# Repacing of the tensor engine's instruction stream in the windowed-attention phase: score matmuls, attention transposes and the projection tiles that fill between them

A Trainium2 kernel in Tile, reviewed for correctness before it was run.

## The reference

~~~python
import jax, jax.numpy as jnp
from jax import lax
import numpy as np
D_MODEL = 1024
BATCH = 1
SEQ = 2048
DEPTH = 1
GRID_W = 64
HEAD_DIM = 64
A_HEADS = D_MODEL // (2 * HEAD_DIM)
A_KV_HEADS = A_HEADS // 4
A_WINDOW = 128
A_BLOCK = 128
B_HEADS = D_MODEL // (2 * HEAD_DIM)
B_KH_MAX = 8
B_KW = 16
D_FF = 4 * D_MODEL
EPS = 1e-6
A_WIDTH = A_HEADS * HEAD_DIM
A_KV_WIDTH = A_KV_HEADS * HEAD_DIM
B_WIDTH = B_HEADS * HEAD_DIM
IN_WIDTH = A_WIDTH + 2 * A_KV_WIDTH + 3 * B_WIDTH + 2 * D_MODEL
kernel_name = "hybrid_window_gqa_natten_gated_encoder"
def rms_norm(x, g):
    xf = x.astype(jnp.float32)
    var = jnp.mean(xf * xf, axis=-1, keepdims=True)
    return (xf * lax.rsqrt(var + EPS)).astype(x.dtype) * g
def alibi_slopes(n):
    return 2.0 ** (-8.0 * jnp.arange(1, n + 1, dtype=jnp.float32) / n)
def windowed_gqa(q, k, v, sink):
    b, s, _, d = q.shape
    nb = s // A_BLOCK
    grp = A_HEADS // A_KV_HEADS
    qb = q.reshape(b, nb, A_BLOCK, A_KV_HEADS, grp, d)
    pad = ((0, 0), (A_BLOCK, A_BLOCK), (0, 0), (0, 0))
    kp = jnp.pad(k, pad)
    vp = jnp.pad(v, pad)
    slopes = alibi_slopes(A_HEADS).reshape(A_KV_HEADS, grp)
    sink_f = sink.astype(jnp.float32).reshape(A_KV_HEADS, grp)
    scale = d ** -0.5
    def block(i):
        qi = qb[:, i]
        ki = lax.dynamic_slice_in_dim(kp, i * A_BLOCK, 3 * A_BLOCK, axis=1)
        vi = lax.dynamic_slice_in_dim(vp, i * A_BLOCK, 3 * A_BLOCK, axis=1)
        q_pos = i * A_BLOCK + jnp.arange(A_BLOCK)
        k_pos = (i - 1) * A_BLOCK + jnp.arange(3 * A_BLOCK)
        dist = jnp.abs(q_pos[:, None] - k_pos[None, :])
        valid = (dist <= A_WINDOW) & (k_pos[None, :] >= 0) & (k_pos[None, :] < s)
        sc = jnp.einsum('bqkgd,bskd->bkgqs', qi, ki).astype(jnp.float32) * scale
        sc = sc - slopes[:, :, None, None] * dist.astype(jnp.float32)
        sc = jnp.where(valid, sc, -jnp.inf)
        sink_col = jnp.broadcast_to(sink_f[None, :, :, None, None], sc.shape[:-1] + (1,))
        p = jax.nn.softmax(jnp.concatenate([sc, sink_col], axis=-1), axis=-1)[..., :-1]
        return jnp.einsum('bkgqs,bskd->bqkgd', p.astype(v.dtype), vi)
    out = lax.map(block, jnp.arange(nb))
    return jnp.moveaxis(out, 0, 1).reshape(b, s, A_WIDTH)
def neighborhood_attn(q, k, v, rpb):
    b, s, h, d = q.shape
    rows = s // GRID_W
    kh = min(B_KH_MAX, rows)
    qg = q.reshape(b, rows, GRID_W, h, d)
    kg = k.reshape(b, rows, GRID_W, h, d)
    vg = v.reshape(b, rows, GRID_W, h, d)
    cols = jnp.arange(GRID_W)
    col_start = jnp.clip(cols - B_KW // 2, 0, GRID_W - B_KW)
    col_idx = col_start[:, None] + jnp.arange(B_KW)[None, :]
    dc = col_idx - cols[:, None] + (B_KW - 1)
    rpb_f = rpb.astype(jnp.float32)
    scale = d ** -0.5
    def row(r):
        r0 = jnp.clip(r - kh // 2, 0, rows - kh)
        kr = lax.dynamic_slice_in_dim(kg, r0, kh, axis=1)
        vr = lax.dynamic_slice_in_dim(vg, r0, kh, axis=1)
        kn = kr[:, :, col_idx]
        vn = vr[:, :, col_idx]
        qr = lax.dynamic_index_in_dim(qg, r, axis=1, keepdims=False)
        sc = jnp.einsum('bchd,brckhd->bhcrk', qr, kn).astype(jnp.float32) * scale
        dr = r0 + jnp.arange(kh) - r + (B_KH_MAX - 1)
        bias = rpb_f[:, dr[:, None, None], dc[None, :, :]]
        sc = sc + jnp.transpose(bias, (0, 2, 1, 3))[None]
        p = jax.nn.softmax(sc.reshape(b, h, GRID_W, kh * B_KW), axis=-1)
        p = p.reshape(b, h, GRID_W, kh, B_KW).astype(v.dtype)
        return jnp.einsum('bhcrk,brckhd->bchd', p, vn)
    out = lax.map(row, jnp.arange(rows))
    return jnp.moveaxis(out, 0, 1).reshape(b, s, B_WIDTH)
def setup_inputs(seed: int = 0) -> dict:
    key = jax.random.key(seed)
    ks = jax.random.split(key, 14)
    f32 = jnp.float32
    def nrm(k, shape, scale):
        return jax.random.normal(k, shape, f32) * scale
    return {
        "x": nrm(ks[0], (BATCH, SEQ, D_MODEL), 1.0),
        "norm_mix": 1.0 + nrm(ks[1], (DEPTH, D_MODEL), 0.02),
        "w_in": nrm(ks[2], (DEPTH, D_MODEL, IN_WIDTH), D_MODEL ** -0.5),
        "b_gate": nrm(ks[3], (DEPTH, 2 * D_MODEL), 0.01),
        "sink": nrm(ks[4], (DEPTH, A_HEADS), 0.5),
        "rpb": nrm(ks[5], (DEPTH, B_HEADS, 2 * B_KH_MAX - 1, 2 * B_KW - 1), 0.1),
        "w_proj_a": nrm(ks[6], (DEPTH, A_WIDTH, D_MODEL), A_WIDTH ** -0.5),
        "w_proj_b": nrm(ks[7], (DEPTH, B_WIDTH, D_MODEL), B_WIDTH ** -0.5),
        "w_out": nrm(ks[8], (DEPTH, D_MODEL, D_MODEL), D_MODEL ** -0.5),
        "norm_mlp": 1.0 + nrm(ks[9], (DEPTH, D_MODEL), 0.02),
        "w_up": nrm(ks[10], (DEPTH, D_MODEL, D_FF), D_MODEL ** -0.5),
        "w_down": nrm(ks[11], (DEPTH, D_FF, D_MODEL), D_FF ** -0.5),
        "norm_final": 1.0 + nrm(ks[12], (D_MODEL,), 0.02),
    }
def reference(x, norm_mix, w_in, b_gate, sink, rpb, w_proj_a, w_proj_b, w_out,
              norm_mlp, w_up, w_down, norm_final):
    b, s, _ = x.shape
    sizes = [A_WIDTH, A_KV_WIDTH, A_KV_WIDTH, B_WIDTH, B_WIDTH, B_WIDTH, D_MODEL, D_MODEL]
    offsets = [int(o) for o in np.cumsum(sizes)[:-1]]
    for l in range(DEPTH):
        h = rms_norm(x, norm_mix[l])
        z = h @ w_in[l]
        q_a, k_a, v_a, q_b, k_b, v_b, g_a, g_b = jnp.split(z, offsets, axis=-1)
        y_a = windowed_gqa(q_a.reshape(b, s, A_HEADS, HEAD_DIM),
                           k_a.reshape(b, s, A_KV_HEADS, HEAD_DIM),
                           v_a.reshape(b, s, A_KV_HEADS, HEAD_DIM), sink[l])
        y_b = neighborhood_attn(q_b.reshape(b, s, B_HEADS, HEAD_DIM),
                                k_b.reshape(b, s, B_HEADS, HEAD_DIM),
                                v_b.reshape(b, s, B_HEADS, HEAD_DIM), rpb[l])
        gates = jax.nn.sigmoid((jnp.concatenate([g_a, g_b], axis=-1) + b_gate[l])
                               .astype(jnp.float32)).astype(x.dtype)
        merged = (gates[..., :D_MODEL] * (y_a @ w_proj_a[l])
                  + gates[..., D_MODEL:] * (y_b @ w_proj_b[l]))
        x = x + merged @ w_out[l]
        h2 = rms_norm(x, norm_mlp[l])
        x = x + jnp.square(jax.nn.relu(h2 @ w_up[l])) @ w_down[l]
    return rms_norm(x, norm_final)
_drawn_inputs = setup_inputs
def setup_inputs(seed=0):
    import zlib
    import numpy as np
    out = dict(_drawn_inputs(seed))
    spreads = {}
    factors = {'norm_mix': 8.0,
     'b_gate': 39.19,
     'sink': 8.0,
     'rpb': 6.998,
     'norm_mlp': 9.203,
     'norm_final': 8.252}
    for name, (base, spread) in spreads.items():
        noise = np.random.default_rng([zlib.crc32(name.encode()), seed]).standard_normal(out[name].shape)
        drawn = base * np.exp(spread * noise) if base else spread * noise
        out[name] = __import__('jax').numpy.asarray(drawn.astype(out[name].dtype))
    for name, factor in factors.items():
        out[name] = (out[name] * factor).astype(out[name].dtype)
    return out
~~~

## The kernel before

This version passed the check below.

Parts that the change does not touch are left out, as marked.

~~~python
from contextlib import ExitStack, nullcontext
import concourse.bass as bass
import concourse.tile as tile
from concourse import mybir
from concourse.masks import make_identity
from concourse._compat import with_exitstack
F32 = mybir.dt.float32
F32R = mybir.dt.float32r
AF = mybir.ActivationFunctionType
ALU = mybir.AluOpType
PSUM = bass.MemoryType.PSUM
DRAM = bass.MemoryType.DRAM
D = 1024
S = 2048
HD = 64
AH = 8
BH = 8
FF = 4096
EPS = 1e-6
P = 128
KC = D // P
NB = 4
BT = 512
ROWS = 32
GW = 64
NEG = -1.0e30
A_Q = 32
A_K = A_Q + 256
O_QA, O_KA, O_VA, O_QB, O_KB, O_VB, O_GA, O_GB = 0, 512, 640, 768, 1280, 1792, 2304, 3328
B_R0 = [0, 4, 12, 20]
B_NR = [12, 16, 16, 12]
B_C0 = [0, 8, 24, 40]
B_W = [24, 32, 32, 24]
B_USE = [(0, 1), (0, 2), (0, 2), (1, 2), (1, 2), (2, 2), (2, 2), (3, 1)]
T_ROWS = 26
T_RO = 12
T_COFF = [8, 8, 8, 15]
T_W = [24, 32, 32, 24]
JT = [0, 1, 1, 2]
IT = [0, 1, 1, 2]
# ... lines 41 to 76 left out
def encoder_layer(ctx, tc, x, norm_mix, w_in, b_gate, sink, rpb, w_pa, w_pb, w_out,
                  norm_mlp, w_up, w_down, norm_final, dist_a, mask_b, out):
    nc = tc.nc
    V, A, G, PE, SY = nc.vector, nc.scalar, nc.gpsimd, nc.tensor, nc.sync
    def pool(name, side=None, space=None, stack=None):
# ... lines 82 to 86 left out
        return (stack or ctx).enter_context(tc.tile_pool(name=name, bufs=1, **kw))
# ... lines 88 to 94 left out
    def psum(tag, bufs):
        n_ps[0] += 1
        return pps[tag].tile([P, 512], F32, tag=tag, bufs=bufs, name=f"{tag}_{n_ps[0]}")
    n_t = [0]
    def T(pl, shape, dt, tag, bufs):
        n_t[0] += 1
        pl = pl[tag] if isinstance(pl, dict) else pl
        return pl.tile(shape, dt, tag=tag, bufs=bufs, name=f"{tag}_{n_t[0]}")
    ident = cp.tile([P, P], F32, name="ident")
    make_identity(nc, ident)
    g_mix = cp.tile([P, KC], F32, name="g_mix")
    bg = cp.tile([P, 24], F32, name="bg")
    sink_t = cp.tile([P, AH], F32, name="sink_t")
    power = cr.tile([P, 1], F32, name="power")
    G.memset(power, -0.5)
    warm = cp.tile([P, 1], F32, name="warm")
# ... lines 111 to 117 left out
    qs_a = [[dp.tile([P, 4, 8, P], F32, name=f"qs_a{g}{m}") for m in range(2)] for g in range(2)]
    ks_a = [dp.tile([2, P, S // 2], F32, name=f"ks_a{m}") for m in range(2)]
    vs_a = [dp.tile([2, P, 8, P], F32, name=f"vs_a{m}") for m in range(2)]
    qs_b = [dp.tile([2, P, 4, 4, P], F32, name=f"qs_b{t}") for t in range(4)]
    ks_b = [dp.tile([2, P, S], F32, name=f"ks_b{t}") for t in range(4)]
    vs_b = [dp.tile([4 * GW, 4, 512], F32, name=f"vs_b{t}") for t in range(4)]
    h1d = [dp.tile([D, BT], F32, name=f"h1d{b}") for b in range(2)]
    zg = [[dp.tile([2, D, BT], F32, name=f"zg{b}")] for b in range(NB)]
    y_a = [dp.tile([256, S], F32, name=f"y_a{g}") for g in range(2)]
    y_b = [dp.tile([P, S], F32, name=f"y_b{t}") for t in range(4)]
    x2d = [dp.tile([BT, D], F32, name=f"x2d{b}") for b in range(NB)]
    tabs = [dp.tile([BH, T_ROWS * w], F32, name=f"tab{n}") for n, w in enumerate((24, 32, 24))]
# ... lines 130 to 132 left out
    def flush(keep=0, queue=A):
        while len(pending) > keep:
            queue.dma_start(*pending.pop(0))
    def split_weights(raw, hl, eng):
# ... lines 137 to 140 left out
    def load_slice(parts):
        raw = T(wp, [P, KC, P], F32, "raw", 3)
        at = 0
        for ap, n in parts:
# ... lines 145 to 147 left out
    def split_slice(raw, eng=None):
        hl = T(wp, [P, 2, KC, P], F32R, "whl", 2)
        split_weights(raw, hl, eng or G)
        return hl
    def cols(w, c, n=P):
        return w[:, c : c + n]
    def mm3(ps, lh, ll, rh, rl, first, last):
        PE.matmul(ps, lh, rh, start=first, stop=False)
        PE.matmul(ps, lh, rl, start=False, stop=False)
        return PE.matmul(ps, ll, rh, start=False, stop=last).ins
    def feature_tile(ps, hl, pages):
        for _ in feature_steps(ps, hl, pages):
            pass
    issued = [None]
    def feature_steps(ps, hl, pages):
        hi, lo = pages
        for k in range(KC):
            issued[0] = mm3(ps, hl[:, 0, k, :], hl[:, 1, k, :], hi[k // 4][:, k % 4, :], lo[k // 4][:, k % 4, :],
                            k == 0, k == KC - 1)
            if k < KC - 1:
                yield "step"
    last_dma = [None]
    def load_tile(pl, tag, bufs, rows):
        t = T(pl, [P, D], F32, tag, bufs)
        last_dma[0] = SY.dma_start(t, rows).ins
        return t
    def rstd_shared(pl, t):
# ... lines 175 to 183 left out
        return r
    def rstd_of(pl, t, jp=None, mean=False):
        st = T(pl, [P, 4], F32, "st", 4)
        junk = T(pl if jp is None else jp, [P, 512], F32, "junk", 1)
# ... lines 188 to 194 left out
        return r
    def normalised(pl, tiles, jp=None, by_scalar=False):
        for t in tiles:
            if by_scalar:
# ... lines 199 to 222 left out
    def turned(ps, tiles, k):
        for t in range(4):
            PE.transpose(ps[:, t * P : (t + 1) * P], tiles[t][:, k * P : (k + 1) * P], ident)
    def add(eng, out, a, b, op=ALU.add):
        return eng.tensor_tensor(out=out, in0=a, in1=b, op=op).ins
    casts, copied = [], [None]
    def split(src, hi, lo, eng):
        casts.append(A.copy(hi, src).ins)
        return eng.tensor_tensor(out=lo, in0=src, in1=hi.bitcast(F32), op=ALU.subtract).ins
    def mm3s(ps, lh, ll, rh, rl, first, last):
        PE.matmul(ps, lh, rh, start=first, stop=False, skip_group_check=True)
        PE.matmul(ps, lh, rl, start=False, stop=False, skip_group_check=True)
        PE.matmul(ps, ll, rh, start=False, stop=last, skip_group_check=True)
    def halves(t):
        return t[:, 0:2], t[:, 2:4]
# ... lines 238 to 240 left out
    PAGE = [P, 4, BT]
# ... lines 242 to 249 left out
    def zbank(pl, bufs=1):
        n_ps[0] += 1
        return pl.tile([P, 512], F32, tag="b", bufs=bufs, name=f"zb_{n_ps[0]}")
# ... lines 253 to 271 left out
    def x_tiles(pl, b, bufs):
        out = []
        for t in range(4):
            xt = T(pl, [P, D], F32, "xin", bufs) if t < bufs else in_v2[0]()
            if b > 1:
                for a in range(4):
                    r = b * BT + a * P + t * 32
                    SY.dma_start(xt[32 * a : 32 * a + 32], xf[r : r + 32])
            else:
                r = b * BT + t * P
                last_dma[0] = SY.dma_start(xt, xf[r : r + P]).ins
            out.append(xt)
        return out
    ORDER = (1, 2, 5, 6, 7, 4, 3)
    def in_weights(c, w):
        return [row_half(c, w, p) for p in range(2)]
    def left_parts(src, w, eng):
        hl = in_whl()[:, :, :, 0:w]
        last_part[0] = split(src, hl[:, 0], hl[:, 1], eng)
        return hl
    last_part, last_low = [None], [None]
    def in_left(ws, w, skip=(), behind=None):
        a11, a21 = ws[0][:, :, 0:w], ws[0][:, :, w : 2 * w]
        a12, a22 = ws[1][:, :, 0:w], ws[1][:, :, w : 2 * w]
        def parts(src, eng):
            return left_parts(src, w, eng)
        s1, s2 = None, None
        for n in ORDER:
            if n in skip:
                continue
            with tc.issue_after(behind[0]) if behind else nullcontext():
                if n == 5:
                    s1 = in_sum()[:, :, 0:w]
                    add(V, s1, a21, a22)
                elif n == 6:
                    add(V, a21, a11, a21, ALU.subtract)
                    s2 = in_sum()[:, :, 0:w]
                    add(V, s2, a22, a21, ALU.subtract)
                elif n == 3:
                    add(V, a12, a12, s2, ALU.subtract)
            yield parts({1: a11, 2: a12, 5: s1, 6: s2, 7: a21, 4: a22, 3: a12}[n], V)
    def v_parts(col, b, vt, p2, v2):
        for t in range(4):
            PE.transpose(p2[:, t * P : (t + 1) * P], vt[:, t * P : (t + 1) * P], ident)
        if col == O_VA:
            vv = v2.rearrange("p (e t z d) -> p e t z d", e=2, t=4, z=2)
            p2v = p2.rearrange("p (t e d) -> p e t d", t=4, e=2)
            dst = vs_a[b // 2].rearrange("e p c d -> p e (c d)")[:, :, b % 2 * BT : (b % 2 + 1) * BT]
            out = [(dst, v2.rearrange("p (e d) -> p e d", e=2))]
        else:
            vv = v2.rearrange("p (r e c z d) -> p r e c z d", r=2, e=2, c=2, z=2)
            p2v = p2.rearrange("p (c r e d) -> p r e c d", c=2, r=2, e=2)
            dst = vs_b[(col - O_VB) // P].rearrange("(x r s) b f -> x r s b f", r=2, s=2)
            out = [(dst[:, :, i, b], v2[i * GW : (i + 1) * GW].rearrange("p (r f) -> p r f", r=2)) for i in range(2)]
        z = 3 if col == O_VA else 4
        hi, lo = (vv[(slice(None),) * z + (n,)] for n in range(2))
        A.copy(hi.bitcast(F32R), p2v)
        V.tensor_tensor(out=lo.bitcast(F32R), in0=p2v, in1=hi, op=ALU.subtract)
        return out
    def qk_parts(col, b, src, t2):
        th, tl = t2[:, 0], t2[:, 1]
        if O_QB <= col < O_VB:
            if col < O_KB:
                pv = src.rearrange("p (r j c) -> p j r c", r=8, j=4)
                hv, hr, lr = (flipped(t) for t in (th, th.bitcast(F32R), tl.bitcast(F32R)))
            else:
                pv = src.rearrange("p (q r x) -> p q r x", q=2, r=4)
                hv, hr, lr = (t.rearrange("p (q x r) -> p q r x", q=2, r=4)
                              for t in (th, th.bitcast(F32R), tl.bitcast(F32R)))
            A.copy(hr, pv)
            V.tensor_tensor(out=lr, in0=pv, in1=hv, op=ALU.subtract)
        else:
            scale = 1.0 if col == O_KA else 0.125
            A.activation(th.bitcast(F32R), src, AF.Copy, scale=scale)
            last_low[0] = V.scalar_tensor_tensor(out=tl.bitcast(F32R), in0=src, scalar=scale, in1=th,
                                                 op0=ALU.mult, op1=ALU.subtract).ins
        parts = [(e, t2[e * 64 : e * 64 + 64]) for e in range(2)]
        if col < O_KA:
            dst, h = qs_a[col // 256][b // 2], col // P % 2 * 2
            dst = dst.rearrange("(z p) h i q -> p z h (i q)", z=2)
            return [(dst[:, :, h + e, b % 2 * BT : (b % 2 + 1) * BT], t) for e, t in parts]
        if O_QB <= col < O_KB:
            dst = qs_b[(col - O_QB) // P]
# ... lines 355 to 374 left out
    def in_quad(c, w, lf, right, ybanks=ypool, zbanks=zpool):
        na = w // P
        x, y, z = [None] * 2, [None] * 2, [None] * 2
        c1, u2, c22 = [None] * 2, [None] * 2, [None] * 2
        for n in ORDER:
            hl, (rh, rl) = next(lf), right[n]
            for a in range(na):
# ... lines 382 to 392 left out
                if n == 1:
                    c1[a] = in_c()
                    copied[0] = A.copy(c1[a], ps).ins
                elif n == 2:
                    in_result(first, 0, ps, True)
                elif n == 6:
                    u2[a] = in_c()
                    add(V, u2[a], ps, c1[a])
                elif n == 7:
                    c22[a] = in_c()
                    add(V, c22[a], ps, c1[a])
                    add(V, c22[a], z[a], c22[a])
                    in_result(second, 1, c22[a], False)
                elif n == 4:
                    add(V, c1[a], ps, c1[a])
                    in_result(second, 0, c1[a], False)
                elif n == 3:
                    add(V, u2[a], ps, u2[a])
                    in_result(first, 1, u2[a], False)
            yield
    def scaled(out, ps, k):
        A.activation(out, ps, AF.Copy, scale=g_mix[:, k : k + 1])
# ... lines 415 to 417 left out
    QUADS = [(O_KA, P), (O_QA, 256), (O_QB, 256), (O_KB, 256), (O_VB, 256)]
# ... lines 419 to 423 left out
    tiles = [x_tiles(xp, 0, 8), None]
    with nc.allow_non_contiguous_dma(reason="small per-feature vectors"):
        SY.dma_start(g_mix, norm_mix[0].rearrange("(k p) -> p k", p=P))
    ws0 = [row_half(*QUADS[0], p) for p in range(2)]
    ws1 = [row_half(*QUADS[1], 0)]
    tiles[1] = x_tiles(xp, 1, 8)
    ws1.append(row_half(*QUADS[1], 1))
    with tc.issue_after(last_dma[0]), nc.allow_non_contiguous_dma(reason="small per-feature vectors"):
        SY.dma_start(bg[:, 0:16], b_gate[0].rearrange("(k p) -> p k", p=P))
        SY.dma_start(sink_t, bcast(sink[0], AH))
# ... lines 434 to 436 left out
    tbanks = [(tpool, 2), (zpool[0], 1), (tpool, 2), (zpool[1], 1), (ypool[0], 1), (ypool[1], 1)]
    for k in range(KC):
        ps = zbank(*tbanks[k % 6])
        turned(ps, tiles[0], k)
        h, l = (t[:, k % 4] for t in right[1 + k // 4])
        scaled(h, ps, k)
        last_low[0] = scaled_less(l, ps, k, h.bitcast(F32)).ins
    sums0, sums1 = [last_low[0]], [None]
    t1, t3 = in_raw(), in_raw()
    quad0 = in_quad(*QUADS[0], in_left(ws0, P, behind=sums0), right, xpool[1:], xpool[:1])
    quad1 = in_quad(*QUADS[1], in_left(ws1, 256, behind=sums1), right)
    next(quad0)
    next(quad0)
# ... lines 450 to 455 left out
    def operands2():
        while True:
            yield ops2.pop(0)
    quad2 = in_quad(*QUADS[2], operands2(), right)
    for p in range(2):
# ... lines 461 to 464 left out
        if p == 0:
            with tc.issue_after(last_part[0]):
                for o, h, l in zip(halves(t1), *map(halves, right[1])):
                    add(V, o, h.bitcast(F32), l.bitcast(F32))
# ... lines 469 to 471 left out
    def page_parts(n, t, eng):
        for s, h, l in zip(halves(t), *map(halves, right[n])):
            split(s, h, l, eng)
    for k in range(KC):
        ps = zbank(*tbanks[k % 6])
        turned(ps, tiles[1], k)
# ... lines 478 to 512 left out
    def bias_tables():
        rp = rpb[0]
        for n, (w, lo_rel) in enumerate(((24, -8), (32, -8), (24, -15))):
# ... lines 516 to 522 left out
            SY.dma_start(tabs[n], tb)
    for q in range(2, len(QUADS)):
        if q == 5:
            s_v.close()
# ... lines 527 to 531 left out
        lf = list(in_left(ws, 256, (1, 2) if q == 2 else ()))
        if q + 1 < len(QUADS):
            ws = in_weights(*QUADS[q + 1])
        if q in (5, 6):
# ... lines 536 to 540 left out
        for n, _ in enumerate(quad2 if q == 2 else in_quad(*QUADS[q], iter(lf), right)):
            if q == 6 and n == 0:
                for t, behind in zip(xt, 2 * [copied[0]] + 2 * [casts[4]]):
                    with tc.issue_after(behind):
                        normalised(xp, [t], Junk(), by_scalar=True)
            if q in (5, 6) and 2 <= n < 6:
# ... lines 547 to 559 left out
    def h_pages(b):
        hi, lo = [], []
        for p in range(2):
            h, l = (T(hpl[2 * (b - 2) + p], PAGE, F32R, "hT", 2) for _ in range(2))
            for n, (hh, ll) in enumerate(zip(halves(h), halves(l))):
                raw = T(wp, [P, KC, P], F32, "raw", 3).rearrange("p (k a) c -> p k (a c)", k=2)
                r = p * BT + n * 256
                SY.dma_start(raw, h1d[b - 2][r : r + 256, :].rearrange("(k p) t -> p k t", p=P))
                for k in range(2):
                    gain = g_mix[:, p * 4 + n * 2 + k : p * 4 + n * 2 + k + 1]
                    A.activation(hh[:, k], raw[:, k], AF.Copy, scale=gain)
                    V.scalar_tensor_tensor(out=ll[:, k], in0=raw[:, k], scalar=gain, in1=hh[:, k].bitcast(F32),
                                           op0=ALU.mult, op1=ALU.subtract)
            hi.append(h)
            lo.append(l)
        hp[b] = hi, lo
    h_pages(2)
    def qk_tile(col, scale, tiled=False):
        raw = load_slice([(cols(w_in[0], col), KC)])
        yield
        hl = split_slice(raw, V if col == O_KA else G)
        yield
        for b in (2, 3):
            ps = psum("mm", 2)
            yield from feature_steps(ps, hl, hp[b])
            out = qk_parts(col, b, ps, T(wp, [P, 2, BT], F32, "z", 3))
            for dst, t in out:
                SY.dma_start(dst, t)
            yield
    def v_tile(col):
        raw = load_slice([(cols(w_in[0], col), KC)])
        yield
        hl = split_slice(raw, V if col == O_VA else G)
        yield
        for b in (2, 3):
            ps = psum("mm", 2)
            yield from feature_steps(ps, hl, hp[b])
            vt = T(wp, [P, 2, BT], F32, "z", 3)[:, 0]
            A.copy(vt, ps)
            out = v_parts(col, b, vt, psum("mm", 2), T(wp, [P, 2, BT], F32, "z", 3).rearrange("p a b -> p (a b)"))
            for dst, t in out:
                SY.dma_start(dst, t)
            yield
    bias_a = [None] * 2
    head_of = T(ap_, [P, 4], F32, "byhead", 1)
    slope, sink_p = head_of[:, 0:2], head_of[:, 2:4]
    for h in range(4):
        at = slice(h * A_Q, (h + 1) * A_Q)
        for g in range(2):
            G.memset(slope[at, g : g + 1], 2.0 ** -(4 * g + h + 1))
        G.tensor_copy(out=sink_p[at], in_=sink_t[at].rearrange("p (g h) -> p g h", g=2)[:, :, h])
    def make_bias_a(g):
        t = T(ap_, [P, A_K], F32, f"biasa{g}", 1)
        SY.dma_start(t, dist_a)
        G.tensor_scalar(t, t, slope[:, g : g + 1], 1.0, ALU.mult, ALU.mult)
        bias_a[g] = t
    done, began, shares = [], [], []
    kas = [T(ap_, [P, 2, S], F32R, f"ka{g}", 1) for g in range(2)]
    vas = [T(ap_, [P, 16, P], F32R, f"va{g}", 1) for g in range(2)]
    sas = [T(ap_, [P, 4, 384], F32, "sa", 4) for _ in range(4)]
    for t in sas:
        for u in range(4):
            for lo, hi in ((0, u * A_Q), (u * A_Q + A_K, 384)):
                if lo < hi:
                    G.memset(t[:, u, lo:hi], 0.0)
    def load_kv(g, m, behind=None):
        k, kd = kas[g][:, :, m * (S // 2) : (m + 1) * (S // 2)], ks_a[m][g]
        with tc.issue_after(behind) if behind else nullcontext():
            SY.dma_start(k[:, 0].bitcast(F32), kd)
            SY.dma_start(k[0:64, 1].bitcast(F32), kd[64:128])
            SY.dma_start(k[64:128, 1].bitcast(F32), kd[0:64])
            SY.dma_start(vas[g][:, 8 * m : 8 * m + 8].bitcast(F32), vs_a[m][g])
    def in_turn():
        return tc.issue_after(issued[0]) if issued[0] else nullcontext()
    class Unit:
        def __init__(self, g, i):
            self.g, self.i = g, i
            self.c0, self.c1 = (1 if i == 0 else 0), (2 if i == 15 else 3)
            self.span = [(max(u * A_Q, self.c0 * P), min(u * A_Q + A_K, self.c1 * P)) for u in range(4)]
        def load(self):
            self.by_head = T(ap_, [P, 4, P], F32, "qraw", 3)
            self.s = sas[len(began) % 4]
            began.append(SY.dma_start(self.by_head, qs_a[self.g][self.i // 8][:, :, self.i % 8]).ins)
        def order(self):
            self.q = T(ap_, [P, 4, 4, A_Q], F32R, "qa", 2)
            G.tensor_copy(out=self.q.rearrange("p u h q -> p h u q"),
                          in_=self.by_head.rearrange("p h (u q) -> p h u q", u=4))
        def score(self, u, forced=True):
            g, s = self.g, self.s
            if u == 0:
                if bias_a[g] is None:
                    with tc.issue_after(shares[2]):
                        make_bias_a(g)
                self.st = T(ap_, [P, 8, 4], F32, "sta", 8)
# ... lines 654 to 658 left out
            ps = psum("s", 3)
            with in_turn() if forced else nullcontext():
                for z in range(2):
                    ins = PE.matmul(ps[:, :n], self.q[:, u].rearrange("p h q -> p (h q)"), kas[g][:, z, base + lo : base + hi],
                                    start=z == 0, stop=z == 1).ins
            if forced:
                issued[0] = ins
            V.tensor_tensor_reduce(out=s[:, u, lo:hi], in0=ps[:, :n], in1=bias_a[g][:, lo - u * A_Q : hi - u * A_Q],
                                   scale=1.0, scalar=sink_g, op0=ALU.add, op1=ALU.max, accum_out=mx[:, u : u + 1])
# ... lines 668 to 675 left out
            for u, (lo, hi) in enumerate(self.span):
                share = G.tensor_scalar(s[:, u, lo:hi], s[:, u, lo:hi], ri[:, u : u + 1], 1.0, ALU.mult, ALU.mult)
            shares.append(share.ins)
        def turn(self, c):
            pt = psum("pt", 2)
            with in_turn():
                for u in range(4):
                    ins = PE.transpose(pt[:, u * P : (u + 1) * P], self.s[:, u, c * P : (c + 1) * P], ident).ins
            issued[0] = ins
            ph = T(ap_, [P, 512], F32R, "ph", 3)
            pl = T(ap_, [P, 512], F32R, "pl", 3)
# ... lines 687 to 689 left out
        def product(self, c, ph, pl):
            g, i, c0, c1 = self.g, self.i, self.c0, self.c1
            v = vas[g]
            if c == c0:
                self.po = psum("av", 1)
            po = self.po
            with in_turn():
                PE.matmul(po, v[:, i - 1 + c, :], ph, start=c == c0, stop=False)
                issued[0] = PE.matmul(po, v[:, i - 1 + c, :], pl, start=False, stop=c == c1 - 1).ins
            if c < c1 - 1:
                return
            t = T(ap_, [64, 512], F32, "ya", 2)
# ... lines 702 to 708 left out
    def chain(gens):
        for k, g in enumerate(gens):
            if k + 2 < len(gens):
                next(gens[k + 2])
            if 0 < k < len(gens) - 1:
                next(gens[k + 1])
            yield from g
    def drive(units, live, last, ahead=2):
        for u in units:
            next(u)
            live.append(u)
            if len(live) > ahead:
                next(live.pop(0), None)
        while last and live:
            next(live.pop(0), None)
    def paced(filler, pieces, total, lag):
        for n in pieces:
            at = min(n * 32 // total - lag, 31)
            with tc.issue_after(done[at]) if at >= 0 else nullcontext():
                piece(filler)
    def piece(filler):
        while next(filler, None):
            pass
    def gate_tile(f, blocks):
        raw = load_slice([(cols(w_in[0], O_GA + f * P), KC)])
        yield
        hl = split_slice(raw)
        yield
        for b in blocks:
            ps = psum("mm", 2)
            yield from feature_steps(ps, hl, hp[b])
            z = T(wp, [P, 2, BT], F32, "z", 3)[:, 0]
            A.copy(z, ps)
            A.dma_start(zg[b][0][f // 8, (f % 8) * P : (f % 8 + 1) * P, :], z)
            yield
    dense = [qk_tile(O_KA, 1.0), v_tile(O_VA)]
    dense += [qk_tile(O_QA + t * P, 0.125) for t in range(4)]
    for t in range(4):
        dense.append(qk_tile(O_KB + t * P, 0.125))
        dense.append(qk_tile(O_QB + t * P, 1.0, tiled=True))
        dense.append(v_tile(O_VB + t * P))
    dense += [gate_tile(f, (2, 3)) for f in range(16)]
    for n in (0, 0, 1):
        next(dense[n])
    h_pages(3)
    next(dense[1])
    fill = chain(dense)
    make_bias_a(1)
    for g in (1, 0):
        load_kv(g, 0)
    units = [Unit(g, i) for g in (1, 0) for i in range(7)] + [Unit(g, i) for g in range(2) for i in range(7, 16)]
    AHEAD, FIRST, PLAIN = 3, 20, 24 * KC
    def prepare(n):
        if n + 2 < len(units):
            units[n + 2].load()
        if n + 1 < len(units):
            units[n + 1].order()
    units[0].load()
    units[1].load()
    units[0].order()
    for n in range(AHEAD):
        prepare(n)
        for u in range(4):
            units[n].score(u, False)
    given = 0
    def plain(upto):
        nonlocal given
        while given < upto:
            with in_turn():
                next(fill)
            given += 1
    plain(FIRST)
    chunks = [(n, c) for n, x in enumerate(units) for c in range(x.c0, x.c1)]
    behind = []
    for at, (n, c) in enumerate(chunks):
        x = units[n]
        if c == x.c0:
            if n == 9:
                flush(queue=SY)
                for g in range(2):
                    load_kv(g, 1, began[8 + 3 * g])
            if n + AHEAD < len(units):
                prepare(n + AHEAD)
        behind.append((x, c, *x.turn(c)))
        if n + AHEAD < len(units):
            for u in {0: (0, 1), 1: (2, 3)}[c - x.c0] if x.c1 - x.c0 == 2 else {0: (0,), 1: (1, 2), 2: (3,)}[c]:
                units[n + AHEAD].score(u)
        plain(FIRST + (at + 1) * (PLAIN - FIRST) // len(chunks))
        if len(behind) > 1:
            y, *z = behind.pop(0)
            y.product(*z)
    y, *z = behind.pop(0)
    y.product(*z)
    live = []
    issued[0] = None
    del done[:]
    flush(queue=SY)
    s_a.close()
    s_b = ExitStack()
    bp = pools(s_b, "right", ("masks", "kb0", "qb0", "braw0", "biass0", "stb", "biass1", "qb1", "qb2", "biasl", "braw1", "kb1"), "b")
    bp.update(pools(s_b, "left", ("sb0", "sb1", "sb2", "vb0", "vb1", "vb2", "phb", "plb", "yb"), "b"))
    boff, bstart, btotal = bias_layout()
    last_exp, last_parts, n_raw, n_short = [None], [None], [0], [0]
    yb = T(bp, [P, BT], F32, "yb", 1)
    masks = T(bp, [P, btotal], F32, "masks", 1)
    with tc.issue_after(began[20]):
        SY.dma_start(masks, mask_b)
    jstart = {0: bstart[0], 1: bstart[2], 2: bstart[4]}
    def make_bias_b(h, jt):
        j = (0, 1, 3)[jt]
        w = B_W[j]
        t = T(bp, [P, 1280 if jt == 1 else 1024], F32, "biasl" if jt == 1 else f"biass{n_short[0] % 2}", 1)[:, : 40 * w]
        n_short[0] += jt != 1
        raw = T(bp, [P, 512], F32, f"braw{(n_raw[0] + 1) % 2 if n_raw[0] > 1 else 0}", 1)[:, : 16 * w]
        n_raw[0] += 1
        first = h * T_ROWS * w + (T_RO - 11) * w + (B_C0[j] - 16 * j - 15 + T_COFF[j])
        src = bass.AP(tabs[jt].tensor, tabs[jt].offset + first, [[w, 8], [1, 16], [1, 16 * w]])
        with tc.issue_after(began[20]):
            SY.dma_start(raw, src)
        for i in (0, 1, 3):
            n = B_NR[i] * w
            o = boff[(jt, IT[i])]
            at = (B_R0[i] - 8 * i + 4) * w
            out, mask, rows = t[:, o : o + n], masks[:, jstart[jt] + o : jstart[jt] + o + n], raw[:, at : at + n]
            G.tensor_tensor(out=out.rearrange("p (q x r) -> p q x r", x=w, r=4),
                            in0=rows.rearrange("p (q r x) -> p q x r", x=w, r=4),
                            in1=mask.rearrange("p (q x r) -> p q x r", x=w, r=4), op=ALU.add)
# ... lines 836 to 843 left out
    def attn_b(n_u, h, j, k, bias):
# ... lines 845 to 848 left out
        SY.dma_start(q.bitcast(F32), qs_b[t][e][:, :, j])
        yield
        v = T(bp, [P, 8, P], F32R, f"vb{n_u % 3}", 1)
        SY.dma_start(v[: 4 * w].rearrange("p (b c) d -> p b (c d)", b=4).bitcast(F32),
# ... lines 853 to 857 left out
        for i in range(4):
            n = B_NR[i] * w
            ps = psum("s", 3)
            for z in range(2):
                PE.matmul(ps[:, :n], q[:, i, :],
                          kv[:, z, B_R0[i] // 4 : (B_R0[i] + B_NR[i]) // 4, 4 * B_C0[j] : 4 * (B_C0[j] + w)],
                          start=z == 0, stop=z == 1)
# ... lines 865 to 870 left out
        for i in range(4):
            n = B_NR[i] * w
            last_exp[0] = A.activation(s[i][:, :n], s[i][:, :n], AF.Exp, bias=nm[:, i : i + 1], scale=0.125,
                                       accum_out=sm[:, i : i + 1]).ins
        V.reciprocal(ri, sm)
        for i in range(4):
            n = B_NR[i] * w
            G.tensor_scalar(s[i][:, :n], s[i][:, :n], ri[:, i : i + 1], 1.0, ALU.mult, ALU.mult)
        yield
        flush(queue=SY)
        po = psum("av", 1)
        first = True
        for pair in range(4):
            pt = psum("pt", 2)
            at, pieces = 0, []
            for c in (2 * pair, 2 * pair + 1):
                i0, ni = B_USE[c]
                for i in range(i0, i0 + ni):
                    rr = (4 * c - B_R0[i]) * w
                    PE.transpose(pt[:kp, at + (i - i0) * P : at + (i - i0 + 1) * P], s[i][:, rr : rr + kp], ident)
                pieces.append((c, i0, ni, at))
                at += ni * P
            ph = T(bp, [P, 512], F32R, "phb", 3)
            pl = T(bp, [P, 512], F32R, "plb", 3)
            last_parts[0] = (A.copy(ph[:kp, :at], pt[:kp, :at]).ins,
                             V.tensor_tensor(out=pl[:kp, :at], in0=pt[:kp, :at], in1=ph[:kp, :at].bitcast(F32),
                                             op=ALU.subtract).ins)
            if pair == 0:
                pieces.reverse()
            for c, i0, ni, o in pieces:
                for z, src in enumerate((ph, pl)):
                    last = PE.matmul(po[:, i0 * P : (i0 + ni) * P], v[:kp, c, :],
                              src[:kp, o : o + ni * P], start=first, stop=(c == 7 and z == 1),
                              skip_group_check=True).ins
                    first = False
        done.append(last)
        at = n_u % 2 * 64
# ... lines 908 to 912 left out
    def all_b():
        for h in range(BH):
            k = load_k(h)
            for n, j in enumerate((0, 3, 1, 2) if h == 0 else range(4)):
# ... lines 917 to 919 left out
                next(u)
                yield u
    def ahead_of(units, n):
        ready = []
        for u in units:
            ready.append(u)
            if len(ready) > n:
                yield ready.pop(0)
        yield from ready
    units = ahead_of(all_b(), 1)
    drive((next(units) for _ in range(15)), live, False)
    paced(fill, range(20), 38, 4)
    flush(queue=SY)
    drive(units, live, True)
    flush(queue=SY)
    s_b.close()
    s_pg = ExitStack()
    p4 = pools(s_pg, "right", ("page", "yraw", "z", "ht"), "m")
    def load_y(b):
        yh, yl = [], []
        for n in range(2):
            h = T(p4, [P, 4, BT], F32R, "page", 4)
            l = T(p4, [P, 4, BT], F32R, "page", 4)
            for c in range(4):
                raw = T(p4, [P, BT], F32, "yraw", 6)
                src = (y_a[c // 2][(c % 2) * P : (c % 2 + 1) * P] if n == 0 else y_b[c])[:, b * BT : (b + 1) * BT]
                last_dma[0] = SY.dma_start(raw, src).ins
                hc, lc = h[:, c], l[:, c]
                if n == 1:
                    raw = flipped(raw)
                    hc, lc = (t.rearrange("p (r j c) -> p j r c", r=8, j=4) for t in (hc, lc))
                with ExitStack() as behind:
                    if b == 0:
                        for ins in last_parts[0]:
                            behind.enter_context(tc.issue_after(ins))
                    A.copy(hc, raw)
                    V.tensor_tensor(out=lc, in0=raw, in1=hc.bitcast(F32), op=ALU.subtract)
# ... lines 957 to 960 left out
    first_load = last_dma[0]
    paced(fill, range(20, 44), 38, 4)
    s_h.close()
    h2d = [dp.tile([D, BT], F32, name=f"h2d{b}") for b in range(NB)]
# ... lines 965 to 969 left out
    g_mlp = g_mix
    with nc.allow_non_contiguous_dma(reason="small per-feature vectors"):
        SY.dma_start(g_mlp, norm_mlp[0].rearrange("(k p) -> p k", p=P))
    class Unused:
# ... lines 974 to 987 left out
    def bank():
        n_b[0] += 1
        return pms[(n_b[0] - 1) % 8].tile([P, 512], F32, tag="b", bufs=1, name=f"b_{n_b[0]}")
    ats = [None] + [[dp.tile([P, 2, BT], F32, name=f"at{n}_{k}") for k in range(16)] for n in range(1, 8)]
# ... lines 992 to 1007 left out
    def up_weights(q):
# ... lines 1009 to 1013 left out
        return ws
    def up_left(ws, behind=None):
        a11, a21 = ws[0][:, :, 0:256], ws[0][:, :, 256:512]
        a12, a22 = ws[1][:, :, 0:256], ws[1][:, :, 256:512]
        out = {}
        def parts(src, eng):
            hl = up_whl()
            split(src, hl[:, 0], hl[:, 1], eng)
            return hl
        with tc.issue_after(behind) if behind else nullcontext():
            out[1] = parts(a11, V)
        s1 = up_rings["S"]()
        with tc.issue_after(behind) if behind else nullcontext():
            add(V, s1, a21, a22)
        out[5] = parts(s1, V)
# ... lines 1029 to 1038 left out
    h2s_d = {n: dp.tile([BT, BT], F32, name=f"h2sum{n}") for n in (5, 6, 7, 4)}
    h2p_d = {n: [dp.tile([BT, BT], F32, name=f"h2part{n}{z}") for z in range(2)] for n in (1, 5)}
    stored = [None]
    def parts_ahead(n):
        src = h2d[2] if n == 1 else h2s_d[n]
        for k in range(4):
            lo, hi = up_rings["chunk"](), up_rings["chunk"]()
            with tc.issue_after(stored[0]) if k == 0 and stored[0] else nullcontext():
                SY.dma_start(lo, src[k * P : (k + 1) * P, :])
            yield
# ... lines 1049 to 1306 left out
    X, Y, Z, W = ([r() for _ in range(8)] for r in rows)
# ... lines 1308 to 1444 left out
_INS = ["x", "norm_mix", "w_in", "b_gate", "sink", "rpb", "w_proj_a", "w_proj_b", "w_out",
        "norm_mlp", "w_up", "w_down", "norm_final"]
_OUTS = [((1, 2048, 1024), "float32")]
def kernel(**inputs):
# ... lines 1449 to 1457 left out
    for name, a in named:
        arrays[f"in_{name}_dram"] = a
        args.append(nc.dram_tensor(f"in_{name}_dram", a.shape, _mybir.dt.from_np(a.dtype), kind="ExternalInput").ap())
    for i, (shape, dtype) in enumerate(_OUTS):
        dt = _mybir.dt.from_np(_np.dtype(dtype))
        args.append(nc.dram_tensor(f"out_{i}_dram", shape, dt, kind="ExternalOutput").ap())
# ... lines 1464 to 1469 left out
~~~

## The change

The change spreads TensorE work more evenly through the windowed-attention phase. The first units' scores are interleaved with projection steps at the points listed in `FIRST`, and later steps are metered by a cost model using `SCORE` and `STEP`. Value tiles yield `"turn"` between evacuating their product and transposing it, so other TensorE work can run while ScalarE copies. `plain` remembers that a transpose is owed and issues it, in turn, ahead of the next projection step.

~~~diff
--- before.py
+++ after.py
@@ -311,9 +311,9 @@
                     add(V, a12, a12, s2, ALU.subtract)
             yield parts({1: a11, 2: a12, 5: s1, 6: s2, 7: a21, 4: a22, 3: a12}[n], V)
     def v_parts(col, b, vt, p2, v2):
         for t in range(4):
-            PE.transpose(p2[:, t * P : (t + 1) * P], vt[:, t * P : (t + 1) * P], ident)
+            issued[0] = PE.transpose(p2[:, t * P : (t + 1) * P], vt[:, t * P : (t + 1) * P], ident).ins
         if col == O_VA:
             vv = v2.rearrange("p (e t z d) -> p e t z d", e=2, t=4, z=2)
             p2v = p2.rearrange("p (t e d) -> p e t d", t=4, e=2)
             dst = vs_a[b // 2].rearrange("e p c d -> p e (c d)")[:, :, b % 2 * BT : (b % 2 + 1) * BT]
@@ -595,8 +595,9 @@
             ps = psum("mm", 2)
             yield from feature_steps(ps, hl, hp[b])
             vt = T(wp, [P, 2, BT], F32, "z", 3)[:, 0]
             A.copy(vt, ps)
+            yield "turn"
             out = v_parts(col, b, vt, psum("mm", 2), T(wp, [P, 2, BT], F32, "z", 3).rearrange("p a b -> p (a b)"))
             for dst, t in out:
                 SY.dma_start(dst, t)
             yield
@@ -756,31 +757,38 @@
     make_bias_a(1)
     for g in (1, 0):
         load_kv(g, 0)
     units = [Unit(g, i) for g in (1, 0) for i in range(7)] + [Unit(g, i) for g in range(2) for i in range(7, 16)]
-    AHEAD, FIRST, PLAIN = 3, 20, 24 * KC
+    AHEAD, PLAIN, SCORE, STEP = 3, 24 * KC, 0.27, 0.68
+    FIRST = {(0, 3): 12, (1, 2): 14, (2, 0): 16, (2, 2): 18, (3, 0): 21}
     def prepare(n):
         if n + 2 < len(units):
             units[n + 2].load()
         if n + 1 < len(units):
             units[n + 1].order()
+    given, owed = 0, [False]
+    def plain(upto):
+        nonlocal given
+        while given < upto:
+            if owed[0]:
+                with in_turn():
+                    next(fill)
+            with in_turn():
+                owed[0] = next(fill) == "turn"
+            given += 1
     units[0].load()
     units[1].load()
     units[0].order()
     for n in range(AHEAD):
         prepare(n)
         for u in range(4):
-            units[n].score(u, False)
-    given = 0
-    def plain(upto):
-        nonlocal given
-        while given < upto:
-            with in_turn():
-                next(fill)
-            given += 1
-    plain(FIRST)
+            if (n, u) in FIRST:
+                plain(FIRST[n, u])
+            units[n].score(u, n + u >= 3)
+    plain(FIRST[AHEAD, 0])
     chunks = [(n, c) for n, x in enumerate(units) for c in range(x.c0, x.c1)]
-    behind = []
+    behind, scored, begin = [], 0, given
+    whole = (PLAIN - given) * STEP + 4 * (len(units) - AHEAD) * SCORE
     for at, (n, c) in enumerate(chunks):
         x = units[n]
         if c == x.c0:
             if n == 9:
@@ -790,11 +798,12 @@
             if n + AHEAD < len(units):
                 prepare(n + AHEAD)
         behind.append((x, c, *x.turn(c)))
         if n + AHEAD < len(units):
-            for u in {0: (0, 1), 1: (2, 3)}[c - x.c0] if x.c1 - x.c0 == 2 else {0: (0,), 1: (1, 2), 2: (3,)}[c]:
+            for u in {0: (0, 1), 1: (2, 3)}[c - x.c0] if x.c1 - x.c0 == 2 else {0: (0, 1), 1: (2, 3), 2: ()}[c]:
                 units[n + AHEAD].score(u)
-        plain(FIRST + (at + 1) * (PLAIN - FIRST) // len(chunks))
+                scored += 1
+        plain(begin + round(((at + 1) / len(chunks) * whole - scored * SCORE) / STEP))
         if len(behind) > 1:
             y, *z = behind.pop(0)
             y.product(*z)
     y, *z = behind.pop(0)
~~~

## The check

The check is the build for the chip, then a run in the instruction-level simulator with its race detector on. The run must end, and the outputs must be finite and agree with the reference within bounds. The ways it can end:

A. it passes
B. a data race: two accesses to the same memory (SBUF, PSUM or DRAM) that nothing orders, a PSUM bank conflict among them
C. a semaphore race: a wait that different increments can meet, or an increment or clear that is not ordered with a wait and can change what the wait sees
D. deadlock or hang: instructions wait on each other for ever, whether the build finds the cycle, the simulator stops, or the run times out
E. NaN or inf turns up in an output or on the way
F. wrong values: finite, but they differ from the reference by more than the check allows
G. a read of memory that was never written or still holds another tile's data, or an access out of bounds
H. the build refuses the kernel: no space, an operand or instruction that the hardware rules do not allow, or a check of the builder such as low-precision accumulation
I. the chip stops the program with an error

## The review, before the run

**Generator counts (least trusted).** `feature_steps` yields seven times per block, because `if k < KC - 1` suppresses the eighth yield. A `qk_tile` or `gate_tile` block therefore takes 8 `next` calls. A `v_tile` block now takes 9: seven steps, then `yield "turn"`, then the transposes, stores and final yield.

`plain` still adds 8 to `given` per block. The ninth call happens only when a later trip of `while given < upto` finds `owed[0]` set.

The last trip works out as follows:
- 32 units minus `AHEAD` gives 29 units scored in the loop, so `scored` ends at 116.
- `begin` is 21, and `whole` is 171 × 0.68 + 116 × 0.27.
- The last target is therefore 21 + 171 = 192 = `PLAIN`, which is 24 blocks or 12 tiles.
- In `dense`, those tiles are KA, VA, four QA, KB0, QB0, VB0, KB1, QB1, VB1.
- Block 24 is thus `v_tile(O_VB + P)` with b=3. Call 192 returns `"turn"`, `owed[0]` becomes True and the loop exits.

Nothing between there and the second phase pays this debt. The lines that follow include `live = []`, `issued[0] = None`, `flush(queue=SY)` and `s_a.close()`. `flush` only drains `pending`.

**Consequence for `vs_b[1]`.** The owed `v_parts` call and its stores into `dst[:, :, i, b]` for b=3 are traced by the first `piece` of `paced(fill, range(20), 38, 4)`. That comes after `drive((next(units) for _ in range(15)), live, False)`.

Those 15 units are heads 0, 1 and 2 in full and three units of head 3. Heads 2 and 3 use `vs_b[1]`. Their load views `v` as `"p (b c) d -> p b (c d)", b=4`, so it covers all four b, including the one not yet stored.

Tile orders accesses by the traced sequence. Here it sees a read with no earlier write of those bytes, and orders the later store behind the read. The DRAM there has never been written, so the simulator supplies NaN. What is loaded into `v` goes to `PE.matmul(po..., v[:kp, c, :], ...)`, then `y_b`.

**Consequence for the gates.** 68 − 24 = 44 blocks remain, and `range(20)` plus `range(20, 44)` gives exactly 44 pieces. `piece` stops at the first falsy yield, so the first piece is spent on the leftover transposes. Only 43 blocks follow. The last one, `gate_tile(15)` with b=3, never runs, so `zg[3][0][1, 896:1024]` is never stored.

**VA and VB0.** Their debts are paid, because `plain` runs again after each.

**Windowed-attention inputs.**
- `load_kv(g, 1)` at n == 9 needs 32 steps plus VA's transposes; `given` is 66 by then.
- Unit 15 is loaded at n = 10 and needs QA0 and QA1, 64 steps; `given` is about 71.
- Unit 24 is loaded at n = 19 and needs 96 steps; `given` is about 121.

All safe.

**Score buffers.** Unit n+3 reuses `sas[(n+3) % 4]`, last used by unit n−1, whose turns are all traced earlier. Each unit still scores u = 0..3 exactly once in both dictionaries. Safe.

**PSUM.** `mm` holds `ps` and `p2` in two slots. `ps` is read by `A.copy(vt, ps)` before the yield. `s`, `pt` and `av` keep their counts. Accumulation flags are unchanged. Safe.

**Order edges.** Each `in_turn()` points from an earlier TensorE instruction to a later one. Setting `issued[0]` in `v_parts` keeps that direction. No cycle is visible, and the `z` ring of 3 never needs a tile held behind the deferred transposes.

**`piece` with `"turn"`.** The string is truthy, so later value blocks still complete within one piece. Safe.

**Races.** The late store into `vs_b[1]` is a write after read that Tile guards. The fault is the traced order, not a missing wait.

**Class.** The cause is a read of unwritten DRAM. The simulator marks such bytes with NaN, so the likely visible failure is a non-finite value.

A 0.04, B 0.02, C 0.01, D 0.04, E 0.50, F 0.03, G 0.34, H 0.01, I 0.01

Forecast: E

## The result

The version produced NaN or inf.

~~~text
NonfiniteError: vs_b1_93 has 24576 nan elements, 25%
~~~

## The repair

A later version passed the same check. Against the failing version:

~~~diff
--- before.py
+++ after.py
@@ -802,18 +802,21 @@
             for u in {0: (0, 1), 1: (2, 3)}[c - x.c0] if x.c1 - x.c0 == 2 else {0: (0, 1), 1: (2, 3), 2: ()}[c]:
                 units[n + AHEAD].score(u)
                 scored += 1
         plain(begin + round(((at + 1) / len(chunks) * whole - scored * SCORE) / STEP))
         if len(behind) > 1:
             y, *z = behind.pop(0)
             y.product(*z)
     y, *z = behind.pop(0)
     y.product(*z)
+    if owed[0]:
+        next(fill)
+        owed[0] = False
     live = []
     issued[0] = None
     del done[:]
     flush(queue=SY)
     s_a.close()
     s_b = ExitStack()
     bp = pools(s_b, "right", ("masks", "kb0", "qb0", "braw0", "biass0", "stb", "biass1", "qb1", "qb2", "biasl", "braw1", "kb1"), "b")
     bp.update(pools(s_b, "left", ("sb0", "sb1", "sb2", "vb0", "vb1", "vb2", "phb", "plb", "yb"), "b"))
     boff, bstart, btotal = bias_layout()
~~~

## Why

**The fault.** The change splits the end of a value tile's block in two with `yield "turn"`, and `plain` can stop between the halves.

`feature_steps` yields seven times per block. Before the change, the eighth call to a `v_tile` block ran the last matmuls, the copy, the transposes and the stores. After it, the eighth call ends at `"turn"`, and a ninth call runs `v_parts` and the stores.

`plain` counts only eight of the nine. It issues the ninth through `if owed[0]:`, which stands inside `while given < upto`. `plain` therefore pays a debt only if another counted step follows.

For the last debt none does. `PLAIN` is `24 * KC` = 192, or 24 blocks of eight. In the last trip `scored` is 4 × 29 = 116 and `begin` is 21, so the target is 21 + 171 = 192.

The first twelve tiles of `dense` are KA, VA, four QA, KB0, QB0, VB0, KB1, QB1 and VB1. Call 192 is thus VB1's block b=3 returning `"turn"`. The loop ends with `owed[0]` True, and no line shown between there and the first `paced` call pays it.

**How the message comes about.** The missing stores go to `vs_b[1]`, `dst[:, :, i, b]` with b=3. They are next reached by the first `piece` of `paced(fill, range(20), 38, 4)`. That call comes after `drive((next(units) for _ in range(15)), live, False)`, which covers heads 0 to 2 and three units of head 3. Columns of `O_VB + P` hold heads 2 and 3.

Head 2 begins at j=0, where `B_W` is 24. Its load takes `v[: 4 * w]` as `"p (b c) d -> p b (c d)", b=4`: 96 × 1024 = 98304 elements. One b of four is 96 × 256 = 24576. The tool says "vs_b1_93 has 24576 nan elements, 25%", which is that quarter exactly.

**A second consequence.** 68 − 24 = 44 blocks remain, and the two `paced` calls hand out 44 pieces. The leftover half uses up the first piece, because it ends in a falsy yield. The last block, `gate_tile(15)` with b=3, is then never traced, so its part of `zg[3]` is not stored. The run stopped before this could show.

**The repair.** `if owed[0]:` with `next(fill)` traces the transposes and stores right after the last product and before the neighbourhood phase begins. Tile then orders the reads behind the stores. This cures the fault, because the data is written before it is read. It also puts `fill` back on a block boundary, so 44 pieces again cover 44 blocks. `owed[0] = False` only clears the mark; no later `plain` call is shown.

`FIRST`, `SCORE`, the new score distribution and `issued[0]` in `v_parts` stay as they were, and the repaired version passes.

**Not settled.** The source line of the `v` load is left out, so the tie to head 2's first unit rests on the element counts and the view that is shown. A run with only the gate block missing is not shown.

## On a chip

Yes: the traced order itself is wrong, so on a chip the early neighbourhood units on `vs_b[1]` would load whatever DRAM held before the b=3 stores, and the last gate block would never be stored. The outputs would then be wrong, perhaps with finite numbers. This rests on the code alone; no run on a chip is shown.

## The review in hindsight

The review named the fault and the letter. The deciding step was to count generator calls instead of trusting `given`: "`v_tile` block now takes 9", then to find that the last target is 192 and that "Call 192 returns `"turn"`, `owed[0]` becomes True and the loop exits."

It then looked for whoever pays the debt, found nobody before the 15 driven units, and followed the late store to the earlier read of all four b. Its statement that the simulator marks such bytes with NaN put E (0.50) ahead of G (0.34).

It could have gone one step further. The share of the load that would be NaN, one b of four, follows from the same view and would have given the tool's 25% in advance. Its finding on the gate block follows from the code but was not exercised by the run shown. Its step counts for the windowed-attention loads (66, 71 and 121) hold when worked again.

## What to carry to other kernels

When a generator gains a yield, recount the calls each block takes and compare them with every counter that drives it, including the last trip. Work deferred by a flag needs a payer after the loop as well as inside it wherever the loop can exit with the flag set. Tile orders accesses as the code traces them, so a store traced after its reader is placed behind it, and a scratch tensor in DRAM is then read unwritten. A consumer that stops at a block boundary also slips by one if it starts in the middle of a block.
